# A change to a kernel

A Trainium2 kernel in raw Bass. Each change is traced through the code before it is run; then its result is given, and at the end why.

## The inputs

From the reference program:

~~~python
D_MODEL = 1024
BATCH = 1
SEQ = 1024
DEPTH = 1
DEC_BATCH = 1
DEC_SEQ = 32
PAST_LEN = 128
CHUNK = 64
HEAD_DIM = 64
CONV_DIM = 256
CONV_K = 3
FOX_HEADS = 8
FOX_DIM = FOX_HEADS * HEAD_DIM
MEM_HEADS = 4
MEM_DIM = MEM_HEADS * HEAD_DIM
N_MEM = 256
MIX_DIM = CONV_DIM + FOX_DIM + MEM_DIM
IN_COLS = 3 * CONV_DIM + 3 * FOX_DIM + FOX_HEADS + MEM_DIM
D_FF = 2816
Q_BLOCK = 128
EPS = 1e-6
F32 = jnp.float32
kernel_name = 'hybrid_streaming_conv_fox_memory_step'
_drawn_inputs = setup_inputs
def setup_inputs(seed: int = 0) -> dict:
    key = jax.random.key(seed)
    ks = jax.random.split(key, 32)
    def nrm(k, shape, scale=1.0):
        return jax.random.normal(k, shape, F32) * scale
    def gain(k, n):
        return 1.0 + 0.02 * jax.random.normal(k, (DEPTH, n), F32)
    return {
        'x_prompt': nrm(ks[0], (BATCH, SEQ, D_MODEL)),
        'x_sample': nrm(ks[1], (DEC_BATCH, DEC_SEQ, D_MODEL)),
        'cache_fox_k': nrm(ks[2], (DEPTH, DEC_BATCH, PAST_LEN, FOX_HEADS, HEAD_DIM)),
        'cache_fox_v': nrm(ks[3], (DEPTH, DEC_BATCH, PAST_LEN, FOX_HEADS, HEAD_DIM)),
        'cache_fox_logf': jax.nn.log_sigmoid(2.0 + nrm(ks[4], (DEPTH, DEC_BATCH, PAST_LEN, FOX_HEADS), 0.5)),
        'state_conv': nrm(ks[5], (DEPTH, DEC_BATCH, CONV_K - 1, CONV_DIM)),
        'cache_mem_k': nrm(ks[6], (DEPTH, DEC_BATCH, N_MEM, MEM_HEADS, HEAD_DIM)),
        'cache_mem_v': nrm(ks[7], (DEPTH, DEC_BATCH, N_MEM, MEM_HEADS, HEAD_DIM)),
        'mem_prompt': nrm(ks[8], (BATCH, N_MEM, D_MODEL)),
        'norm_ffn1': gain(ks[9], D_MODEL),
        'w_ffn1_gate': nrm(ks[10], (DEPTH, D_MODEL, D_FF), D_MODEL ** -0.5),
        'w_ffn1_up': nrm(ks[11], (DEPTH, D_MODEL, D_FF), D_MODEL ** -0.5),
        'w_ffn1_down': nrm(ks[12], (DEPTH, D_FF, D_MODEL), D_FF ** -0.5),
        'norm_mix': gain(ks[13], D_MODEL),
        'w_in': nrm(ks[14], (DEPTH, D_MODEL, IN_COLS), D_MODEL ** -0.5),
        'b_forget': 2.0 + nrm(ks[15], (DEPTH, FOX_HEADS), 0.5),
        'conv_w': nrm(ks[16], (DEPTH, CONV_K, CONV_DIM), CONV_K ** -0.5),
        'conv_b': nrm(ks[17], (DEPTH, CONV_DIM), 0.02),
        'q_norm_fox': gain(ks[18], HEAD_DIM),
        'k_norm_fox': gain(ks[19], HEAD_DIM),
        'q_norm_mem': gain(ks[20], HEAD_DIM),
        'k_norm_mem': gain(ks[21], HEAD_DIM),
        'norm_mem': gain(ks[22], D_MODEL),
        'w_mem_kv': nrm(ks[23], (DEPTH, D_MODEL, 2 * MEM_DIM), D_MODEL ** -0.5),
        'w_out': nrm(ks[24], (DEPTH, MIX_DIM, D_MODEL), MIX_DIM ** -0.5),
        'norm_ffn2': gain(ks[25], D_MODEL),
        'w_ffn2_gate': nrm(ks[26], (DEPTH, D_MODEL, D_FF), D_MODEL ** -0.5),
        'w_ffn2_up': nrm(ks[27], (DEPTH, D_MODEL, D_FF), D_MODEL ** -0.5),
        'w_ffn2_down': nrm(ks[28], (DEPTH, D_FF, D_MODEL), D_FF ** -0.5),
        'norm_final': gain(ks[29], D_MODEL),
    }
def setup_inputs(seed=0):
    import zlib
    import numpy as np
    out = dict(_drawn_inputs(seed))
    spreads = {}
    factors = {'cache_fox_logf': 33.176,
     'norm_ffn1': 4.687,
     'conv_b': 34.477,
     'q_norm_fox': 48.733,
     'k_norm_fox': 7.917,
     'q_norm_mem': 8.0,
     'k_norm_mem': 11.071,
     'norm_mem': 2.786,
     'norm_ffn2': 7.963,
     'norm_final': 8.569,
     'state_conv': 3.53}
    for name, (base, spread) in spreads.items():
        noise = np.random.default_rng([zlib.crc32(name.encode()), seed]).standard_normal(out[name].shape)
        drawn = base * np.exp(spread * noise) if base else spread * noise
        out[name] = __import__('jax').numpy.asarray(drawn.astype(out[name].dtype))
    for name, factor in factors.items():
        out[name] = (out[name] * factor).astype(out[name].dtype)
    return out
~~~

## The kernel

This version passes the check below. Parts that the changes do not touch are left out, as marked.

~~~python
import concourse.bass as bass
import concourse.mybir as mybir
from concourse.alu_op_type import AluOpType as ALU
from contextlib import ExitStack, nullcontext
F32 = mybir.dt.float32
F32R = mybir.dt.float32r
BF16 = mybir.dt.bfloat16
ACT = mybir.ActivationFunctionType
AX = mybir.AxisListType
P = 128
EPS = 1e-6
MASKED = -1e30
EXP_LN_SET = "natural_log_exp_and_others"
SILU_SET = "silu_and_others"
def hybrid_step(nc, i, o):
    D = i["x_prompt"].shape[2]
    SEQ = i["x_prompt"].shape[1]
    DEC = i["x_sample"].shape[1]
# ... lines 19 to 26 left out
    T = SEQ + DEC
# ... lines 28 to 45 left out
    with ctx:
        def sb(name, shape, dt=F32, scope=ctx):
            return scope.enter_context(nc.sbuf_tensor(name, shape, dt))
        def sem(name):
            return ctx.enter_context(nc.semaphore(name))
        PS = ctx.enter_context(nc.psum_tensor("banks", [P, 8 * 512], F32))
        def bank(b, n, rows=P):
            return PS[0:rows, 512 * b:512 * b + n]
# ... lines 54 to 127 left out
        mixf = sb("mix_f32", [P, T], F32, ms_)
# ... lines 129 to 148 left out
        wfh = sb("wf_hi", [P, KT, P], F32R, cs)
        wfl = sb("wf_lo", [P, KT, P], F32R, cs)
# ... lines 151 to 157 stand in the diff
        ck = sb("past_k", [P, 2, P], F32, xs)
        Q1 = sb("q_hi_lo", [P, PAIR, T], F32R, xs)
        Q2 = sb("q_hi_and_max", [P, PAIR, T], F32R, xs)
# ... lines 161 to 168 left out
        PRT = sb("probsT", [P, 4, 512], F32, xs)
        junk = sb("scores_minusF", [P, SEQ], F32, xs)
        nF = sb("minusF", [P, PAIR, KEYS], F32, xs)
        memtok1 = sb("mem_by_token", [P, D], F32, xs)
        xs.close()
# ... lines 174 to 187 left out
        memf = [b[:, 0:4 * NMEM].rearrange("p (k n) -> p k n", k=4) for b in (mixf, vT)]
# ... lines 189 to 202 left out
        FFN = semaphores("ffn", "gate_loaded up_loaded gate_sums up_sums gate_hi up_hi gate_lo up_lo gate_sums_lo "
                         "up_sums_lo gate_done up_done gate_m1 up_m1 gate_c up_c silu prod stored forms forms_hi forms_lo "
# ... lines 205 to 207 left out
        NORM = {1: semaphores("norm", "squares sums mean rough dve hi lo")}
        fg = semaphores("forget", "wloaded wsplit proj dve act past turned copied stored")
# ... lines 210 to 216 stand in the diff
        s_xkeep, s_xback = sem("x_kept"), sem("x_back")
        mp = semaphores("memprep", "loaded scaled act dve turned hi lo")
        fin = semaphores("final", "turned dve act gain stored_a stored_b stored_c")
        row_stored = (fin["stored_a"], fin["stored_b"], fin["stored_c"])
        ITER = {"conv": CONV // P, "fox": FOX // P, "mem": MEM // P}
        MIXER = [(k, it) for k in ("conv", "fox", "mem") for it in range(ITER[k])]
        ATTEND = MIXER[ITER["conv"]:ITER["conv"] + ITER["fox"]]
        NG = len(ATTEND)
        MEMV = ITER["conv"] + NG
# ... lines 226 to 238 left out
        PROJ = {"fox": [(x, b, c) for b, x in enumerate("qkv") for c in range(3)]}
        PBANK = {"fox": [0, 1, 2, 3, 4, 5, 0, 1, 7]}
        NORMED = {k: [n for n, u in enumerate(PROJ[k]) if u[0] != "v"] for k in PROJ}
        SUMS_IN = {"fox": {n: n - 1 for n in range(1, 7)}}
# ... lines 243 to 286 left out
        BLOCKS = {k: key_blocks(k) for k in FULL}
        PARTS = {k: [(n, u[0], u[6], DEC if u[4] == SEQ else 512, 512 * (u[4] // 512))
# ... lines 289 to 298 left out
        NPROJ = {k: len(PROJ[k]) for k in PROJ}
        NSQ = {k: len(NORMED[k]) for k in PROJ}
        NRM = {k: nrm_count(k, NSQ[k] - 1) for k in PROJ}
        NV = {"fox": 3}
        NTT = {k: len(TT[k]) for k in TT}
        NB = {k: len(BLOCKS[k]) for k in BLOCKS}
# ... lines 305 to 308 left out
        def half_rows(j):
            return slice(HD * j, HD * j + HD)
# ... lines 311 to 324 left out
        ROWS = [[(PT, j) for j in range(PAIR)]] + [[(t, j), (t + 1, j)] for j in range(PAIR) for t in range(0, PT, 2)]
        MEM_S = [4, 5]
        MEM_OUT = [[1, 2, 6, 2, 1, 6], [2, 1, 6, 0, 7, 6]]
        MB, MR = 12, len(ROWS)
# ... lines 329 to 335 left out
        def mem_block(p, n):
            x, e = divmod(n, 2)
            j, c = divmod(x, 3)
            q0, w = (512 * c, 512) if c < 2 else (SEQ, DEC)
            return x, j, MEM_KV * p + P * e + (NMEM if c == 2 else 0), 4 * p + e + (2 if c == 2 else 0), q0, w, e == 0
        def mem_rows(p, i):
# ... lines 342 to 352 stand in the diff
        CPIECES = [(0, CN, 0, 0), (CN, CN, 0, 1), (2 * CN, SEQ - 2 * CN, 0, 2), (SEQ, DEC, 2, 2)]
        CBANK = [[6, 4, 5, 7, 0, 1, 2, 3, 6], [4, 5, 6, 7, 0, 1, 2, 3, 4]]
# ... lines 355 to 366 left out
        OBANK = [3, 4, 5, 2, 1, 0, 7, 6]
        OLAST = [3, 2, 1, 0]
        def out_bank(c, d):
            return OLAST[d % 4] if c == 2 else OBANK[d]
# ... lines 371 to 387 left out
        def products(n):
            r = []
            for u in range(NU * n, NU * n + NU):
                zs = RUNS[u][2]
                for which in ("gate", "up"):
                    for x, z in enumerate(zs):
                        b0 = 3 * x if len(zs) == 2 or which == "gate" else 3
# ... lines 395 to 449 left out
        def _(sp):
# ... lines 451 to 648 left out
            def store_tokens(g):
# ... lines 650 to 655 left out
                sp.wait_ge(A["tcopied"], upto(NTT, g + 1))
                dst = o["fox_v_prompt"][0, 0].rearrange("(t p) h d -> p t (h d)", p=P)
                for j in range(PAIR):
                    sp.dma_start(dst[:, :, c + HD * j:c + HD * j + HD], VO[:, 0:PT, j, half_rows(j)])\
                      .then_inc(A["stored"], 16)
                    sample = o["fox_v_sample"][0, 0].rearrange("p h d -> p (h d)")
                    sp.dma_start(sample[:, c + HD * j:c + HD * j + HD], VO[0:DEC, PT, j, half_rows(j)])\
                      .then_inc(A["stored"], 16)
            def store_mem_tokens(p):
                c = p * P
                sp.wait_ge(A["tcopied"], mem(p, "tcopied", 1))
                dst = o["mem_k_prompt"][0, 0].rearrange("(t p) h d -> p t (h d)", p=P)
                sp.dma_start(dst[:, :, c:c + P], ktok[:, 2 * p:2 * p + 2, :]).then_inc(A["stored"], 16)
                sp.wait_ge(A["tcopied"], mem(p, "tcopied", 2))
                dst = o["mem_v_prompt"][0, 0].rearrange("(t p) h d -> p t (h d)", p=P)
                for j in range(PAIR):
                    sp.dma_start(dst[:, :, c + HD * j:c + HD * j + HD], VO[:, 4 * p:4 * p + 2, j, half_rows(j)])\
                      .then_inc(A["stored"], 16)
# ... lines 674 to 682 left out
            sp.dma_start(negF_rows, FN[:, :]).then_inc(fg["stored"], 16)
            sp.wait_ge(fg["stored"], 16)
# ... lines 685 to 687 left out
            with nc.allow_non_contiguous_dma(reason="8 columns"):
                sp.dma_start(o["fox_logf_prompt"][0, 0].rearrange("(t p) h -> p t h", p=P), ltok[:, 0:PT, :])\
                  .then_inc(fg["stored"], 16)
                sp.dma_start(o["fox_logf_sample"][0, 0], ltok[0:DEC, PT, :]).then_inc(fg["stored"], 16)
            for t in range(2):
                sp.dma_start(memtok[t], memory[:, t, :]).then_inc(mp["loaded"], 16)
            for g, (kind, it) in enumerate(ATTEND):
# ... lines 695 to 697 left out
                if g + 1 < NG:
                    load_minusF(g + 1)
                    load_cached(g + 1)
# ... lines 701 to 707 stand in the diff
            sp.wait_ge(W["lo"], 3 * len(MIXER))
            sp.wait_ge(A["proj"], mem(1, "proj", 2))
# ... lines 710 to 713 left out
            sp.wait_ge(MIX["stored"], 16 * MEMV)
            for x in range(2):
                sp.dma_start(hl[:, 3 * x:3 * x + 3, :].bitcast(F32), mix_rows[3 * x:3 * x + 3].rearrange("b p n -> p b n"))\
                  .then_inc(MIX[f"loaded{x}"], 16)
# ... lines 718 to 724 stand in the diff
            sp.wait_ge(OUT["lo"], 4)
            load_w_out(7)
            for p in range(2):
                sp.wait_ge(A["pv"], mem(p, "pv", MB))
                sp.wait_ge(A["stored"], mem(p, "stored", 48))
# ... lines 730 to 741 left out
            for n, done in enumerate(row_stored):
                sp.wait_ge(done, 16 * len(range(n, NT, 3)))
            sp.wait_ge(CONVS["stored"], 32 * ITER["conv"])
            sp.wait_ge(fg["stored"], 48)
# ... lines 746 to 852 left out
        def _(act):
# ... lines 854 to 968 left out
            def final_squares(r):
                tiles = FRUNS[r]
                for x, t in enumerate(tiles):
# ... lines 972 to 979 left out
                    act.activation(astg[0:n].rearrange("p a j n -> p (a j n)")[:, 0:D], bank(FBANK[t], D, n), ACT.Square,
                                   scale=float(D) ** -0.5, accum_out=f_cols(r, 0)[0:n, x:x + 1]).then_inc(fin["act"], 1)
# ... lines 982 to 1106 left out
            def conv_step(it):
                L = CONVS
                for p, (s, w, sh, c) in enumerate(CPIECES):
# ... lines 1110 to 1116 left out
                    act.activation(cacc[:, s:s + w], cin[:, s + sh + 2:s + sh + 2 + w], ACT.Identity,
                                   bias=cvw[:, 3, it:it + 1], scale=cvw[:, 2, it:it + 1]).then_inc(L["act"], 1)
# ... lines 1119 to 1122 left out
            def forget_log():
                act.wait_ge(fg["dve"], 4)
                act.activation(fe[:, :], fe[:, :], ACT.Exp, scale=-1.0).then_inc(fg["act"], 1)
                act.wait_ge(fg["act"], 1)
                act.activation(fe[:, :], fe[:, :], ACT.Ln, bias=onec[0:FH, 0:1]).then_inc(fg["act"], 1)
            def w_out_hi(b):
                act.wait_ge(OUT[f"loaded{b % 4}"], 32)
# ... lines 1130 to 1136 stand in the diff
                proj0, sq0, nrm0, tt0, b0 = (upto(n, g) for n in (NPROJ, NSQ, NRM, NTT, NB))
                def head_rough(m):
# ... lines 1139 to 1146 left out
                def k_hi(c):
# ... lines 1148 to 1151 left out
                    for j in range(PAIR):
                        act.activation(KS1[half_rows(j), j, s:s + w], kT[half_rows(j), s:s + w], ACT.Copy)\
                            .then_inc(A["khi"], 1)
                def q_hi(c):
                    s, w = CHUNKS[c]
                    act.wait_ge(A["nrm"], nrm0 + nrm_count(kind, c))
                    for q in (Q1, Q2):
                        for j in range(PAIR):
                            act.activation(q[half_rows(j), j, s:s + w], qT[half_rows(j), s:s + w], ACT.Copy)\
                                .then_inc(A["qhi"], 1)
                def tokens(q):
                    what, t0, nt, b, at = TT[kind][q]
                    act.wait_ge(A["tturned"], tt0 + max(x for x, y in enumerate(TT[kind]) if y[0] == what and y[3] == b) + 1)
                    n = tile_rows(kind, t0)
                    src = PS[0:n, 512 * b + at:512 * b + at + nt * P].rearrange("p (t n) -> p t n", t=nt)
                    if what == "k":
                        act.activation(ktok[0:n, t0:t0 + nt, :], src, ACT.Copy).then_inc(A["tcopied"], 1)
                        return
                    for j in range(PAIR):
                        mm = act.activation(VO[0:n, t0:t0 + nt, j, half_rows(j)], src[:, :, half_rows(j)], ACT.Copy)
                    mm.then_inc(A["tcopied"], 1)
                def maxima(x):
                    act.wait_ge(A["mturned"], 5 * g + x + 1)
                    if x == 0:
                        act.activation(Q2[HD:HD + 1, 0, SEQ:T], PS[HD:HD + 1, 512 * 2:512 * 2 + DEC], ACT.Copy,
                                       scale=-1.0)
                        act.activation(Q2[0:1, 1, SEQ:T], PS[0:1, 512 * 2 + DEC:512 * 2 + 2 * DEC], ACT.Copy,
                                       scale=-1.0).then_inc(A["mcopied"], 1)
# ... lines 1180 to 1182 left out
                    act.activation(Q2[r:r + 1, j, 512 * h:512 * h + 512], PS[r:r + 1, 512 * b:512 * b + 512], ACT.Copy,
                                   scale=-1.0).then_inc(A["mcopied"], 1)
                def exps(n):
                    j, kc, kr, vo, q0, w = BLOCKS[kind][n][0:6]
                    act.wait_ge(A["keyed"], b0 + n + 1)
                    if b0 + n >= 4:
                        act.wait_ge(A["pv"], b0 + n - 3)
                    dst = PRT[0:kr, (b0 + n) % 4, 0:w]
# ... lines 1191 to 1205 stand in the diff
                    act.activation(vT[:, s:s + w], bank(PBANK[kind][n], w), ACT.Copy).then_inc(A["vcopied"], 1)
                if g == 0:
                    forget_log()
                for n, (what, _, c) in enumerate(PROJ[kind]):
# ... lines 1210 to 1231 left out
                    if n == 7:
                        act.wait_ge(A["stored"], upto(NSTORED, g))
                        tokens(0)
                for q in range(1, 5):
                    tokens(q)
                for x in range(3):
# ... lines 1238 to 1244 stand in the diff
                        v_copy(8)
# ... lines 1246 to 1259 stand in the diff
                    if t:
                        act.wait_ge(mp["act"], t)
# ... lines 1262 to 1281 left out
            def mem_past(p):
                act.wait_ge(A["cturned"], mem(p, "cturned", 1))
                act.wait_ge(A["kdve"], 4 * upto(NKP, NG))
                s = MEM_KV * p + NMEM
                act.activation(kT[:, s:s + NMEM], bank(5 if p else 0, NMEM), ACT.Copy).then_inc(A["past"], 1)
            def mem_k_hi(p):
# ... lines 1288 to 1290 left out
                for j in range(PAIR):
                    act.activation(KS1[half_rows(j), j, s:s + w], kT[half_rows(j), s:s + w], ACT.Copy)\
                        .then_inc(A["khi"], 1)
            def mem_q_hi(p, c):
# ... lines 1295 to 1298 left out
                for q in MEM_Q[p]:
                    for j in range(PAIR):
                        act.activation(q[half_rows(j), j, s:s + w], qT[half_rows(j), s:s + w], ACT.Copy)\
                            .then_inc(A["qhi"], 1)
# ... lines 1303 to 1306 left out
            def mem_tokens(p):
                act.wait_ge(A["stored"], upto(NSTORED, NG))
                act.wait_ge(A["tturned"], mem(p, "tturned", 2 if p else 1))
                c = 512 if p else 512 * 3
                act.activation(ktok[:, 2 * p:2 * p + 2, :], PS[:, c:c + 2 * P].rearrange("p (t n) -> p t n", t=2),
                               ACT.Copy).then_inc(A["tcopied"], 1)
                act.wait_ge(A["tturned"], mem(p, "tturned", 2))
                c = 512 + 2 * P if p else 512 * 4
                src = PS[:, c:c + 2 * P].rearrange("p (t n) -> p t n", t=2)
                for j in range(PAIR):
                    mm = act.activation(VO[:, 4 * p:4 * p + 2, j, half_rows(j)], src[:, :, half_rows(j)], ACT.Copy)
                mm.then_inc(A["tcopied"], 1)
            def mem_maxima(p, x):
                Q2p, b = MEM_Q[p][1], 512 * TURN_BANK[p]
                act.wait_ge(A["mturned"], mem(p, "mturned", x + 1))
                if x == 0:
                    act.activation(Q2p[HD:HD + 1, 0, SEQ:T], PS[HD:HD + 1, b:b + DEC], ACT.Copy, scale=-1.0)
                    act.activation(Q2p[0:1, 1, SEQ:T], PS[0:1, b + DEC:b + 2 * DEC], ACT.Copy, scale=-1.0)\
                        .then_inc(A["mcopied"], 1)
# ... lines 1326 to 1328 left out
                act.activation(Q2p[r:r + 1, j, 512 * h:512 * h + 512], PS[r:r + 1, b:b + 512], ACT.Copy, scale=-1.0)\
                    .then_inc(A["mcopied"], 1)
            def mem_exps(p, n):
                w = mem_block(p, n)[5]
                act.wait_ge(A["keyed"], mem(p, "keyed", n + 1))
                if n >= 4:
                    act.wait_ge(A["pv"], mem(p, "pv", n - 3))
                elif p:
                    act.wait_ge(A["pv"], mem(0, "pv", MB - 3 + n))
# ... lines 1338 to 1356 stand in the diff
                mem_rough(0, 0)
                mem_squares(0, 1)
# ... lines 1359 to 1388 left out
                for n in range(MB):
                    mem_exps(0, n)
                    if n == 1:
# ... lines 1392 to 1411 stand in the diff
            for b in range(4, KT - 1):
# ... lines 1413 to 1415 left out
            ffn(1, lambda c: act.wait_ge(OUT["resid"], KT * min(c + 1, 3)),
                lambda: act.wait_ge(OUT["done"], 2 * KT + 5), lambda: None)
# ... lines 1418 to 1420 left out
        def _(dve):
# ... lines 1422 to 1427 left out
            def rstd(sem_, at, ms, r0, r):
                dve.scalar_tensor_tensor(r, ms, EPS, r0, ALU.add, ALU.mult).then_inc(sem_, 1)
                dve.wait_ge(sem_, at + 1)
                dve.scalar_tensor_tensor(r, r, -0.5, r0, ALU.mult, ALU.mult).then_inc(sem_, 1)
                dve.wait_ge(sem_, at + 2)
                dve.scalar_tensor_tensor(r, r, 1.5, r0, ALU.add, ALU.mult).then_inc(sem_, 1)
                dve.wait_ge(sem_, at + 3)
            def chunk_sums(n, c):
                N, w = NORM[n], CHUNKS[c][1]
                dve.wait_ge(N["squares"], c + 1)
                for st, half in enumerate((4, 2)):
                    if st:
                        dve.wait_ge(N["sums"], 3 * c + st)
                    dve.tensor_tensor(nsq[:, 0:half, 0:w], nsq[:, 0:half, 0:w], nsq[:, half:2 * half, 0:w],
                                      ALU.add).then_inc(N["sums"], 1)
# ... lines 1443 to 1445 left out
                dve.tensor_tensor(nsum[:, 0:w], nsq[:, 0, 0:w], nsq[:, 1, 0:w], ALU.add).then_inc(N["sums"], 1)
# ... lines 1447 to 1829 left out
            def attend(g):
                kind, it = ATTEND[g]
                proj0, sq0, nrm0, b0 = (upto(n, g) for n in (NPROJ, NSQ, NRM, NB))
# ... lines 1833 to 1835 left out
                def normed(m):
# ... lines 1837 to 1843 left out
                    for what, c0, p0, pn in pieces(kind, n):
                        b = 512 * PBANK[kind][n] + p0
                        dve.scalar_tensor_tensor(dst[what][:, c0:c0 + pn], PS[:, b:b + pn], gains[what],
                                                 hr[:, p0:p0 + pn], ALU.mult, ALU.mult).then_inc(A["nrm"], 1)
                def k_parts(c):
# ... lines 1849 to 1852 left out
                    for j in range(PAIR):
                        dve.tensor_copy(KS1[half_rows(1 - j), j, s:s + w], kT[half_rows(j), s:s + w])\
                           .then_inc(A["kdve"], 1)
                    for j in range(PAIR):
                        dve.wait_ge(A["khi"], 2 * upto(NKP, g) + 2 * c + j + 1)
                        r = half_rows(j)
                        dve.tensor_tensor(KS2[r, j, s:s + w], kT[r, s:s + w], KS1[r, j, s:s + w].bitcast(F32),
                                          ALU.subtract).then_inc(A["kdve"], 1)
                def q_lo(c):
                    s, w = CHUNKS[c]
                    for j in range(PAIR):
                        dve.wait_ge(A["qhi"], 12 * g + 4 * c + j + 1)
                        r = half_rows(j)
                        dve.tensor_tensor(Q1[half_rows(1 - j), j, s:s + w], qT[r, s:s + w],
                                          Q1[r, j, s:s + w].bitcast(F32), ALU.subtract).then_inc(A["qlo"], 1)
                def smax(n):
# ... lines 1869 to 1873 left out
                    dve.wait_ge(A["scores"], 18 * g + n + 1)
                    if 18 * g + n:
                        dve.wait_ge(A["smax"], 18 * g + n)
                    dve.tensor_tensor_reduce(junk[0:rows, 0:w], PS[0:rows, b:b + w], nF[0:rows, j, k0:k0 + w], 1.0,
                                             -3e38, ALU.add, ALU.max, m).then_inc(A["smax"], 1)
                def mixed(x):
# ... lines 1880 to 1896 stand in the diff
                    normed(m)
                    if g == 0 and m == 1:
# ... lines 1899 to 1909 left out
                for n in range(18):
                    smax(n)
                for x in range(6):
                    mixed(x)
            def memory_scaled():
                dve.wait_ge(mp["act"], 2)
                dve.tensor_scalar(tiny[:, 2:4], tiny[:, 0:2], 1.0 / D, None, ALU.mult).then_inc(mp["dve"], 1)
                dve.wait_ge(mp["act"], 4)
                rstd(mp["dve"], 1, tiny[:, 2:4], tiny[:, 14:16], tiny[:, 12:14])
                for t in range(2):
                    dve.tensor_scalar(memtok[t], memtok[t], tiny[:, 12 + t:13 + t], None, ALU.mult)\
                       .then_inc(mp["scaled"], 1)
            def mem_normed(p, m):
# ... lines 1923 to 1929 left out
                if what == "q":
                    if p:
                        dve.wait_ge(A["qhi"], mem(0, "qhi", 4 * c + 4))
# ... lines 1933 to 1935 left out
                dve.scalar_tensor_tensor(dst, bank(MEM_BANK[p][n], w), gains, hr[:, 0:w], ALU.mult, ALU.mult)\
                   .then_inc(A["nrm"], 1)
            def mem_k_parts(p):
# ... lines 1939 to 1941 left out
                for j in range(PAIR):
                    dve.tensor_copy(KS1[half_rows(1 - j), j, s:s + w], kT[half_rows(j), s:s + w])\
                       .then_inc(A["kdve"], 1)
                for j in range(PAIR):
                    dve.wait_ge(A["khi"], mem(p, "khi", j + 1))
                    r = half_rows(j)
                    dve.tensor_tensor(KS2[r, j, s:s + w], kT[r, s:s + w], KS1[r, j, s:s + w].bitcast(F32),
                                      ALU.subtract).then_inc(A["kdve"], 1)
            def mem_q_lo(p, c):
                s, w = CHUNKS[c]
                q = MEM_Q[p][0]
                for j in range(PAIR):
                    dve.wait_ge(A["qhi"], mem(p, "qhi", 4 * c + j + 1))
                    r = half_rows(j)
                    dve.tensor_tensor(q[half_rows(1 - j), j, s:s + w], qT[r, s:s + w], q[r, j, s:s + w].bitcast(F32),
                                      ALU.subtract).then_inc(A["qlo"], 1)
            def mem_smax(p, first, last):
                for i in range(first, last + 1):
                    rows = TILES[ROWS[i][0][0]][1]
                    b = 512 * mem_rows(p, i)
                    if p and i == 0:
                        dve.wait_ge(A["mturned"], mem(0, "mturned", 5))
                    dve.wait_ge(A["scores"], mem(p, "scores", i + 1))
                    dve.reduce_max(mcol[0:rows, HD + 2 * i:HD + 2 * i + 2],
                                   PS[0:rows, b:b + 2 * NMEM].rearrange("p (a n) -> p a n", a=2), axis=AX.X)\
                       .then_inc(A["smax"], 1)
            def mem_mixed(p, x):
# ... lines 1969 to 1984 stand in the diff
                dve.wait_ge(MIX["stored"], 16 * MEMV)
# ... lines 1986 to 2038 left out
        def _(pe):
# ... lines 2040 to 2080 left out
            def pair_product(n, which, u, s, z, b0, by_block, means):
                f = FFN
                G, D, C = GSLOT if which == "gate" else USLOT, f[f"{which}_done"], f[f"{which}_c"]
# ... lines 2084 to 2228 left out
            def attend(g):
                kind, it = ATTEND[g]
                proj0, sq0, nrm0, tt0, b0 = (upto(n, g) for n in (NPROJ, NSQ, NRM, NTT, NB))
                v = ITER["conv"] + g
                def head_sums(m):
# ... lines 2234 to 2236 left out
                    pe.wait_ge(A["squares"], sq0 + m + 1)
# ... lines 2238 to 2244 stand in the diff
                    pe.wait_ge(A["ck_loaded"], 16 * g + 16)
                    pe.wait_ge(A["nrm"], nrm0 + nrm_count(kind, 0))
                    pe.transpose(PS[:, 0:P], ck[:, 0, :], ident[:, :]).then_inc(A["cturned"], 1)
                def bank_free(n):
                    b = PBANK[kind][n]
                    if b in PBANK[kind][:n]:
                        pe.wait_ge(A["nrm"], nrm0 + nrm_count(kind, PBANK[kind].index(b)))
# ... lines 2252 to 2258 stand in the diff
                            pe.wait_ge(fg["dve"], 5)
                    elif g == 0 and n == 5:
# ... lines 2261 to 2269 left out
                def turn_tokens(q):
                    what, t0, nt, b, at = TT[kind][q]
                    if what == "k":
                        pe.wait_ge(A["nrm"], nrm0 + NRM["fox"])
# ... lines 2274 to 2279 left out
                    mm.then_inc(A["tturned"], 1)
                def scores(n):
# ... lines 2282 to 2285 left out
                    if n == 0:
                        pe.wait_ge(A["nrm"], nrm0 + NRM[kind])
                        pe.wait_ge(A["qhi"], 12 * g + 12)
                        pe.wait_ge(A["qlo"], 6 * g + 6)
# ... lines 2290 to 2293 left out
                    elif n in (2, 3):
                        pe.wait_ge(A["tcopied"], tt0 + n)
                    if unit_after(kind, n):
                        pe.wait_ge(A["smax"], 18 * g + unit_after(kind, n))
# ... lines 2298 to 2314 left out
                def turn_four(j, h):
                    if j:
# ... lines 2317 to 2319 left out
                        else:
                            pe.wait_ge(A["tcopied"], tt0 + NTT[kind])
                    elif h:
                        pe.wait_ge(A["tcopied"], tt0 + 1)
                        if g == 0:
                            pe.wait_ge(fg["copied"], 5)
                    else:
                        pe.wait_ge(A["mcopied"], 5 * g + 1)
                    for t in range(4):
                        mm = turn_max(2 + PT * j + 4 * h + t, (2, 3, 7, 7)[2 * j + h], t * P)
                    mm.then_inc(A["mturned"], 1)
                def keyed(n):
                    j, kc, kr, vo, q0, w, ob, oc, first, last, diag = BLOCKS[kind][n]
                    if n == 0:
                        pe.wait_ge(A["mcopied"], 5 * g + 3)
                        pe.wait_ge(A["kdve"], 4 * upto(NKP, g + 1))
                    elif n == len(FULL[kind]):
                        pe.wait_ge(A["mcopied"], 5 * g + 5)
                    if n >= 3:
                        pe.wait_ge(A["expd"], b0 + n - 2)
# ... lines 2340 to 2345 left out
                    mm.then_inc(A["keyed"], 1)
                def e_of(vo):
                    return 6 <= vo <= PT
                def last_v(steps):
                    s, w = span(kind, 8)
                    for k in steps:
                        if k == 0:
                            pe.wait_ge(A["smax"], 18 * g + 9)
# ... lines 2354 to 2356 left out
                def weigh(n):
                    j, kc, kr, vo, q0, w, ob, oc, first, last, diag = BLOCKS[kind][n]
                    pe.wait_ge(A["expd"], b0 + n + 1)
                    if n == 0:
                        pe.wait_ge(A["tcopied"], tt0 + 5)
                    elif e_of(vo):
                        pe.wait_ge(A["tcopied"], tt0 + 7)
# ... lines 2364 to 2370 stand in the diff
                    s, w = span(kind, n)
                    if n == 8:
# ... lines 2373 to 2385 left out
                scores(0)
                scores(1)
                turn_tokens(3)
                scores(2)
                scores(3)
                turn_tokens(4)
                scores(4)
                turn_max(0, 2, 0)
                turn_max(1, 2, DEC).then_inc(A["mturned"], 1)
                for n in range(5, 8):
                    scores(n)
                turn_four(0, 0)
                scores(8)
                scores(9)
# ... lines 2400 to 2402 left out
                for n in range(NB[kind] + 2):
                    if n < NB[kind]:
# ... lines 2405 to 2529 left out
            def mem_product(p, n):
                what, c = MEMP[p][n]
                s, w = mem_span(p, n)
                b = "qkv".index(what)
# ... lines 2534 to 2540 stand in the diff
                    pe.wait_ge(A["past"], mem(0, "past", 1))
                elif n in (2, 3):
                    pe.wait_ge(A["nrm"], mem(0, "nrm", 4 * n))
                elif n == 4:
                    pe.wait_ge(A["tcopied"], mem(0, "tcopied", 1))
# ... lines 2546 to 2549 left out
                for k in range(KT):
                    woven(p, n, k)
                    ks = slice(k * P, (k + 1) * P)
                    mm = split3(pe, bank(MEM_BANK[p][n], w), w_hi[:, ks], w_lo[:, ks], xh[:, k, s:s + w], xl[:, k, s:s + w],
# ... lines 2554 to 2560 stand in the diff
            def mem_keyed(p, n):
                x, j, kc, vo, q0, w, first = mem_block(p, n)
                if n == 0:
                    pe.wait_ge(A["mcopied"], mem(p, "mcopied", 3 if p else 5))
                    pe.wait_ge(A["kdve"], mem(p, "kdve", 4))
                elif p and n == 6:
                    pe.wait_ge(A["mcopied"], mem(p, "mcopied", 5))
                if n >= 2:
                    pe.wait_ge(A["expd"], mem(p, "expd", n - 1))
# ... lines 2570 to 2572 left out
                pe.matmul(dst, KS2[:, j, kc:kc + P], q2[:, j, q0:q0 + w], start=False, stop=True).then_inc(A["keyed"], 1)
            def mem_bank_free(p, x):
                if p == 0 and x < 3:
                    pe.wait_ge(A["nrm"], mem(1, "nrm", (8, 12, 12)[x]))
# ... lines 2577 to 2587 stand in the diff
                x, j, kc, vo, q0, w, first = mem_block(p, n)
                pe.wait_ge(A["expd"], mem(p, "expd", n + 1))
                if n == 0:
                    pe.wait_ge(A["tcopied"], mem(p, "tcopied", 2))
# ... lines 2592 to 2595 left out
                pe.matmul(bank(MEM_OUT[p][x], w), VO[:, vo, j, :], PRT[:, n % 4, 0:w], start=first, stop=not first)\
                  .then_inc(A["pv"], 1)
            def mem_pairs():
# ... lines 2599 to 2601 left out
                for n in range(MB + 2):
                    if n < MB:
# ... lines 2604 to 2612 left out
                for n in range(MB + 2):
                    if n < MB:
# ... lines 2615 to 2619 left out
            for g in range(NG):
                attend(g)
            mem_pairs()
            def out_product(c, d, ks):
                s, w = CHUNKS[c]
                if ks[0] == 0 and c == 1:
                    pe.wait_ge(OUT["resid"], d + 1)
# ... lines 2627 to 2633 stand in the diff
                        pe.wait_ge(MIX["lo"], k + 1)
                    h, l = (whi, wlo) if k < 4 else (woh, wol)
# ... lines 2636 to 2638 left out
                if ks[-1] == KT - 1:
                    mm.then_inc(OUT["done"], 1)
# ... lines 2641 to 2683 left out
~~~

## The check

Each version is built for the chip and then run in the instruction-level simulator with its race detector on. The run must end, and the outputs must be finite and agree with the reference within bounds. A version can fail by a data race, a semaphore race, a deadlock, NaN or inf, wrong values, a read of memory that it has not written, or a refusal by the build. The simulator fills memory that was never written with NaN and refuses most reads of bytes that still belong to an earlier tile.

## Change 1, to the kernel above

~~~diff
--- before.py
+++ after.py
@@ -151,7 +151,7 @@
         pastl = sb("past_logf", [P, FH], F32, cs)
         cs.close()
         xs = ExitStack()
-        lr = sb("sum_r0", [P, 512], F32, xs)
+        sb("beside_sums", [P, 512], F32, xs)
         lt = sb("sum_rs", [P, 512], F32, xs)
         mcol = sb("row_max", [P, HD + 20], F32, xs)
         kT = sb("kT", [P, KEYS], F32, xs)
@@ -210,7 +210,7 @@
         W = semaphores("w_mixer", "loaded hi lo")
         CONVS = semaphores("conv", "proj stored state_loaded act dve")
         A = semaphores("att", "ck_loaded cv_loaded minusF_loaded proj squares sums rough nrm vcopied cturned past khi kdve "
-                       "qhi qlo tturned tcopied scores smax mturned mcopied keyed expd pv rough_sum mixed stored")
+                       "qhi qlo tturned tcopied scores smax mturned mcopied keyed expd pv mixed stored")
         s_init = sem("attention_constants")
         MIX = semaphores("mix", "stored loaded0 loaded1 loaded2 hi hi_last lo")
         OUT = semaphores("w_out", "loaded0 loaded1 loaded2 loaded3 hi_early hi lo done resid")
@@ -342,11 +342,11 @@
             return ROW_BANK[p][i % len(ROW_BANK[p])]
         MEM_COUNT = dict(ck_loaded=16, cv_loaded=32, proj=5, squares=4, sums=4, rough=8, nrm=16, vcopied=1, cturned=1,
                          past=1, khi=2, kdve=4, qhi=12, qlo=6, tturned=2, tcopied=2, scores=MR, smax=MR, mturned=5,
-                         mcopied=5, keyed=MB, expd=MB, pv=MB, rough_sum=12, mixed=18, stored=48)
+                         mcopied=5, keyed=MB, expd=MB, pv=MB, mixed=12, stored=48)
         FOX_COUNT = dict(ck_loaded=16, cv_loaded=32, proj=NPROJ["fox"], squares=NSQ["fox"], sums=NSQ["fox"],
                          rough=2 * NSQ["fox"], nrm=NRM["fox"], vcopied=NV["fox"], cturned=1, past=1, khi=2 * NKP["fox"],
                          kdve=4 * NKP["fox"], qhi=12, qlo=6, tturned=NTT["fox"], tcopied=NTT["fox"], scores=18, smax=18,
-                         mturned=5, mcopied=5, keyed=NB["fox"], expd=NB["fox"], pv=NB["fox"], rough_sum=12, mixed=18,
+                         mturned=5, mcopied=5, keyed=NB["fox"], expd=NB["fox"], pv=NB["fox"], mixed=12,
                          stored=NSTORED["fox"])
         def mem(p, name, n):
             return NG * FOX_COUNT[name] + p * MEM_COUNT[name] + n
@@ -701,7 +701,7 @@
                 else:
                     load_mixer(MEMV + 1)
                     load_mem_cached(0)
-                sp.wait_ge(A["mixed"], 18 * g + 18)
+                sp.wait_ge(A["mixed"], 12 * g + 12)
                 store_mix(v)
             load_mem_cached(1)
             store_mem_tokens(0)
@@ -718,7 +718,7 @@
             for b in range(4, 7):
                 sp.wait_ge(OUT["lo"], b - 3)
                 load_w_out(b)
-            sp.wait_ge(A["mixed"], mem(0, "mixed", 18))
+            sp.wait_ge(A["mixed"], mem(0, "mixed", 12))
             store_mix(MEMV)
             sp.wait_ge(MIX["stored"], 16 * MEMV + 16)
             sp.dma_start(hl[:, MEMV, :].bitcast(F32), mix_rows[MEMV]).then_inc(MIX["loaded2"], 16)
@@ -1130,7 +1130,7 @@
                 act.wait_ge(A["pv"], mem(1, "pv", MB))
                 act.activation(woh[:, b - 4, :], raw[:, b - 4, :], ACT.Copy).then_inc(OUT["hi"], 1)
             def last_mix_hi():
-                act.wait_ge(A["mixed"], mem(1, "mixed", 18))
+                act.wait_ge(A["mixed"], mem(1, "mixed", 12))
                 act.activation(hh[:, KT - 1, :], mixf[:, :], ACT.Copy).then_inc(MIX["hi_last"], 1)
             def attend(g):
                 kind, it = ATTEND[g]
@@ -1191,15 +1191,6 @@
                     src = bank(SBANK[n % 3], w, kr)
                     act.activation(dst, src, ACT.Exp, bias=Ftok[0:kr, vo, it * PAIR + j:it * PAIR + j + 1])\
                         .then_inc(A["expd"], 1)
-                def sum_rough(x):
-                    n, j, b, w, s = PARTS[kind][x]
-                    r = half_rows(1 - j)
-                    act.wait_ge(A["pv"], b0 + n + 1)
-                    act.wait_ge(A["mixed"], 18 * g + 3 * x)
-                    at = 2 * (6 * g + x)
-                    act.activation(lr[r, 0:w], bank(b, w)[r], ACT.Ln).then_inc(A["rough_sum"], 1)
-                    act.wait_ge(A["rough_sum"], at + 1)
-                    act.activation(lr[r, 0:w], lr[r, 0:w], ACT.Exp, scale=-1.0).then_inc(A["rough_sum"], 1)
                 def v_copy(n):
                     s, w = span(kind, n)
                     act.wait_ge(A["proj"], proj0 + n + 1)
@@ -1238,7 +1229,6 @@
                     maxima(x)
                 if g == 0:
                     act.wait_ge(fg["copied"], 5)
-                done = 0
                 for n in range(NB[kind]):
                     exps(n)
                     if n == max(V_BEHIND):
@@ -1246,14 +1236,9 @@
                     if n == V_TURNED:
                         tokens(5)
                         tokens(6)
-                    if done < 6 and n >= PARTS[kind][done][0] + 3:
-                        sum_rough(done)
-                        done += 1
                     for h in range(2):
                         if n == TURN2[kind][h]:
                             maxima(3 + h)
-                for x in range(done, 6):
-                    sum_rough(x)
             def memory_rough():
                 act.wait_ge(mp["loaded"], 32)
                 for t in range(2):
@@ -1338,19 +1323,6 @@
                 else:
                     act.wait_ge(A["pv"], upto(NB, NG))
                 act.activation(PRT[:, n % 4, 0:w], bank(MEM_S[n % 2], w), ACT.Exp).then_inc(A["expd"], 1)
-            def mem_sum_rough(p, x):
-                w = mem_block(p, 2 * x)[5]
-                r = half_rows(1 - x // 3)
-                act.wait_ge(A["pv"], mem(p, "pv", 2 * x + 2))
-                if x:
-                    act.wait_ge(A["mixed"], mem(p, "mixed", 3 * x))
-                elif p:
-                    act.wait_ge(A["mixed"], mem(0, "mixed", 18))
-                else:
-                    act.wait_ge(A["mixed"], 18 * NG)
-                act.activation(lr[r, 0:w], bank(MEM_OUT[p][x], w)[r], ACT.Ln).then_inc(A["rough_sum"], 1)
-                act.wait_ge(A["rough_sum"], mem(p, "rough_sum", 2 * x + 1))
-                act.activation(lr[r, 0:w], lr[r, 0:w], ACT.Exp, scale=-1.0).then_inc(A["rough_sum"], 1)
             def mem_pairs():
                 memory_rough()
                 mem_squares(0, 0)
@@ -1392,20 +1364,12 @@
                         mem_rough(1, 3)
                     if n in (2, 3):
                         mem_q_hi(1, n - 1)
-                    if n in (4, 6, 8, 10):
-                        mem_sum_rough(0, n // 2 - 2)
                     if n in (8, 10, 11):
                         mem_maxima(1, (8, 10, 11).index(n))
-                mem_sum_rough(0, 4)
-                mem_sum_rough(0, 5)
                 for n in range(MB):
                     mem_exps(1, n)
                     if n in (1, 3):
                         mem_maxima(1, 3 + n // 2)
-                    if n in (4, 6, 8, 10):
-                        mem_sum_rough(1, n // 2 - 2)
-                mem_sum_rough(1, 4)
-                mem_sum_rough(1, 5)
             for g in range(NG):
                 attend(g)
             mem_pairs()
@@ -1880,17 +1844,12 @@
                     n, j, b, w, s = PARTS[kind][x]
                     r, l = half_rows(j), half_rows(1 - j)
                     b = 512 * b
-                    at = 18 * g + 3 * x
-                    dve.wait_ge(A["rough_sum"], 2 * (6 * g + x) + 2)
-                    dve.tensor_tensor(lt[l, 0:w], PS[l, b:b + w], lr[l, 0:w], ALU.mult).then_inc(A["mixed"], 1)
-                    dve.wait_ge(A["mixed"], at + 1)
-                    dve.scalar_tensor_tensor(lt[r, 0:w], lt[l, 0:w], -2.0, lr[l, 0:w], ALU.add, ALU.mult)\
-                       .then_inc(A["mixed"], 1)
-                    dve.wait_ge(A["mixed"], at + 2)
+                    dve.wait_ge(A["pv"], b0 + n + 1)
+                    dve.reciprocal(lt[r, 0:w], PS[l, b:b + w]).then_inc(A["mixed"], 1)
+                    dve.wait_ge(A["mixed"], 2 * (6 * g + x) + 1)
                     if x == 0:
                         dve.wait_ge(MIX["stored"], 16 * (ITER["conv"] + g))
-                    dve.scalar_tensor_tensor(mixf[r, s:s + w], PS[r, b:b + w], -1.0, lt[r, 0:w], ALU.mult, ALU.mult)\
-                       .then_inc(A["mixed"], 1)
+                    dve.tensor_tensor(mixf[r, s:s + w], PS[r, b:b + w], lt[r, 0:w], ALU.mult).then_inc(A["mixed"], 1)
                 if g == 0:
                     forget_sums()
                 for m in range(NSQ[kind]):
@@ -1969,16 +1928,12 @@
                 _, j, _, _, s, w, _ = mem_block(p, 2 * x)
                 r, l = half_rows(j), half_rows(1 - j)
                 b = 512 * MEM_OUT[p][x]
-                dve.wait_ge(A["rough_sum"], mem(p, "rough_sum", 2 * x + 2))
-                dve.tensor_tensor(lt[l, 0:w], PS[l, b:b + w], lr[l, 0:w], ALU.mult).then_inc(A["mixed"], 1)
-                dve.wait_ge(A["mixed"], mem(p, "mixed", 3 * x + 1))
-                dve.scalar_tensor_tensor(lt[r, 0:w], lt[l, 0:w], -2.0, lr[l, 0:w], ALU.add, ALU.mult)\
-                   .then_inc(A["mixed"], 1)
-                dve.wait_ge(A["mixed"], mem(p, "mixed", 3 * x + 2))
+                dve.wait_ge(A["pv"], mem(p, "pv", 2 * x + 2))
+                dve.reciprocal(lt[r, 0:w], PS[l, b:b + w]).then_inc(A["mixed"], 1)
+                dve.wait_ge(A["mixed"], mem(p, "mixed", 2 * x + 1))
                 if x == 0:
                     dve.wait_ge(MIX["stored"], 16 * (MEMV + p))
-                dve.scalar_tensor_tensor(mixf[r, s:s + w], PS[r, b:b + w], -1.0, lt[r, 0:w], ALU.mult, ALU.mult)\
-                   .then_inc(A["mixed"], 1)
+                dve.tensor_tensor(mixf[r, s:s + w], PS[r, b:b + w], lt[r, 0:w], ALU.mult).then_inc(A["mixed"], 1)
             def mem_pairs():
                 memory_scaled()
                 mem_normed(0, 0)
@@ -2238,7 +2193,7 @@
                     if m >= 2:
                         pe.wait_ge(A["nrm"], nrm0 + nrm_count(kind, m - 2))
                     elif g and m == 1:
-                        pe.wait_ge(A["mixed"], 18 * (g - 1) + 9)
+                        pe.wait_ge(A["mixed"], 12 * (g - 1) + 6)
                     pe.matmul(bank(6 + m % 2, w), onesH[:, :], hsq[:, m % 2, 0:w], start=True, stop=True)\
                       .then_inc(A["sums"], 1)
                 def turn_past():
@@ -2252,7 +2207,7 @@
                         if b == 0:
                             pe.wait_ge(A["past"], g + 1)
                     elif g and b in (0, 1, 4, 5):
-                        pe.wait_ge(A["mixed"], 18 * (g - 1) + {0: 12, 1: 6, 4: 15, 5: 18}[b])
+                        pe.wait_ge(A["mixed"], 12 * (g - 1) + {0: 8, 1: 4, 4: 10, 5: 12}[b])
                     elif g == 0 and n < 5:
                         consumed(ITER["conv"] - 1, 4 + n)
                         if n == 1:
@@ -2364,7 +2319,7 @@
                     if q0 == SEQ and first:
                         pe.wait_ge(A["cv_loaded"], 32 * g + 32)
                         if j:
-                            pe.wait_ge(A["mixed"], 18 * g + 3)
+                            pe.wait_ge(A["mixed"], 12 * g + 2)
                     pe.matmul(PS[:, 512 * ob + oc:512 * ob + oc + w], VO[0:kr, vo, j, :], PRT[0:kr, (b0 + n) % 4, 0:w],
                               start=first, stop=last, skip_group_check=True).then_inc(A["pv"], 1)
                 for n, (what, b, c) in enumerate(PROJ[kind]):
@@ -2534,7 +2489,7 @@
                 v = MEMV + p
                 pe.wait_ge(W["lo"], 3 * v + (min(n, 2) if p else b) + 1)
                 if p == 0 and n < 2:
-                    pe.wait_ge(A["mixed"], 18 * (NG - 1) + (6 if n else 12))
+                    pe.wait_ge(A["mixed"], 12 * (NG - 1) + (4 if n else 8))
                 elif p == 0:
                     pe.wait_ge(mp["dve"], 6)
                 elif n == 1:
@@ -2554,7 +2509,7 @@
                                 k == 0, k == KT - 1)
                 mm.then_inc(A["proj"], 1)
                 if (p, n) == (0, 1):
-                    pe.wait_ge(A["mixed"], 18 * NG)
+                    pe.wait_ge(A["mixed"], 12 * NG)
                     turn_memory()
                 if (p, n) == (0, 3):
                     mem_turn_past(0)
@@ -2577,11 +2532,11 @@
                     if x == 0:
                         pe.wait_ge(A["tcopied"], mem(1, "tcopied", 2))
                 elif p == 0:
-                    pe.wait_ge(A["mixed"], mem(0, "mixed", (6, 3, 9)[x - 3]))
+                    pe.wait_ge(A["mixed"], mem(0, "mixed", (4, 2, 6)[x - 3]))
                 elif x < 3:
-                    pe.wait_ge(A["mixed"], mem(0, "mixed", (12, 15, 18)[x]))
+                    pe.wait_ge(A["mixed"], mem(0, "mixed", (8, 10, 12)[x]))
                 elif x == 5:
-                    pe.wait_ge(A["mixed"], mem(1, "mixed", 9))
+                    pe.wait_ge(A["mixed"], mem(1, "mixed", 6))
                 else:
                     pe.wait_ge(A["smax"], mem(1, "smax", MR))
             def mem_weigh(p, n):
@@ -2627,7 +2582,7 @@
                 elif ks[0] == 0 and c == 2:
                     pe.wait_ge(OUT["resid"], KT + OBANK.index(OLAST[d]) + 1 if d < 4 else KT * 2 + d % 4 + 1)
                 elif ks[0] == 0 and OBANK[d] in (0, 1, 2, 6, 7):
-                    pe.wait_ge(A["mixed"], mem(1, "mixed", {0: 12, 1: 6, 2: 3, 6: 18, 7: 15}[OBANK[d]]))
+                    pe.wait_ge(A["mixed"], mem(1, "mixed", {0: 8, 1: 4, 2: 2, 6: 12, 7: 10}[OBANK[d]]))
                 for k in ks:
                     if c == 0:
                         pe.wait_ge(OUT["lo"], k + 1)
~~~

### Trace

1. The hunks, in order.
 - Tensor `lr` becomes the unnamed `beside_sums`, [P, 512] F32, in `xs`.
 - Semaphore `rough_sum` goes.
 - `mixed` counts go 18 to 12 in `MEM_COUNT` and `FOX_COUNT`.
 - SP waits on `mixed` use 12g + 12 and mem(0, 12).
 - ACT `last_mix_hi` uses mem(1, 12).
 - ACT `sum_rough`, its calls and `done` go.
 - ACT `mem_sum_rough` and its calls go.
 - DVE `mixed(x)` and `mem_mixed` become a `reciprocal` into `lt` and a `tensor_tensor` into `mixf`.
 - PE waits are rescaled in `head_sums`, `bank_free`, `weigh`, `mem_product`, `mem_bank_free` and `out_product`.

2. Layout. `beside_sums` has the same shape, type and scope as `lr`, so `lt`, `mcol`, `kT` and all later `xs` tensors keep their addresses. Nothing writes or reads it in the printed code. Dropping one semaphore frees one. Whether an omitted line still names `lr` or `rough_sum` cannot be seen; every printed use is gone.

3. Arithmetic. The old code formed y = exp(-ln s), then (s*y - 2)*y = -(2 - s*y)*y, then -1 times PS times that: value divided by s. The new code forms 1/s and multiplies by PS[r]. The sign is positive in both. The row maximum is subtracted inside the scores, so s stays well above zero and the reciprocal is finite. No Newton step is needed, since VectorE's reciprocal is not the table guess it replaces.

4. Operands. `dve.reciprocal(lt[r, 0:w], PS[l, b:b + w])` reads PSUM partitions of one half and writes SBUF in the other. The old second operation already moved from `lt[l]` to `lt[r]`, with the same starts 0 and 64. The product takes one PSUM and one SBUF input; the Trainium skill's PSUM page allows at most one tensor input from PSUM. Both dtypes are fp32. `w` is 512 or 32, the same as before. `lt[r, 0:w]` is written by the reciprocal and read in exactly that range.

5. Does the reader see a finished reciprocal? For g = 0, x = 0 the reciprocal raises `mixed` to 1 and the wait is 2*0 + 1 = 1. At g = 1, x = 2 there were 12 + 4 = 16 increments; the reciprocal makes 17 and the wait is 2*(6 + 2) + 1 = 17. At g = 3, x = 5 the wait is 2*23 + 1 = 47 and the product makes 48 = 12*4. For memory p = 0, x = 0 the wait is 48 + 1; for p = 1, x = 5 it is 48 + 12 + 11 = 71, and the product makes 72. The read after write on `lt` is always covered.

6. Is `lt` overwritten too soon? Formerly ACT waited for the previous part before a new guess. Now the reciprocal of x + 1 may be issued right behind the product of x, both on `lt` when j is the same. That is a write after a read on VectorE. The queue is strict FIFO and the skill's VectorE page says a following operation starts after the pipe empties; its stale-data warning concerns a read after a write. The write after write on `lt` is ordered through the wait in step 5, which precedes the next reciprocal.

7. Is the PSUM sum complete? `sum_rough` waited for `pv` at b0 + n + 1; DVE now waits for the same count, with n from `PARTS`. In memory the wait is mem(p, 2x + 2): x = 0 gives 2, after blocks 0 and 1; x = 5 gives 12 = MB. Each matches the `first`/`not first` pair.

8. Bank reuse, fox. Finished part k is now 2k + 2. Bank 1: 6 to 4 (part 1). Bank 0: 12 to 8 (part 3). Bank 4: 15 to 10. Bank 5: 18 to 12. `head_sums` with m = 1: 9 to 6 (part 2). `weigh` with j: 3 to 2 (part 0). `mem_product`: 6/12 to 4/8. All are whole parts, so the PE cannot write while the product still reads.

9. Bank reuse, memory. `MEM_OUT[0]` is 1, 2, 6, 2, 1, 6. Part 3 (bank 2) needs part 1 done: 4. Part 4 (bank 1) needs part 0: 2. Part 5 (bank 6) needs part 2: 6. These are (4, 2, 6). For p = 1, banks 2, 1, 6 were last used by parts 3, 4, 5: 8, 10, 12. Its part 5 needs its part 2: 6. `out_product` on `MEM_OUT[1]` = 2, 1, 6, 0, 7, 6: bank 2 at 2, 1 at 4, 0 at 8, 7 at 10, 6 at 12. All agree.

10. What did ACT lose with its `pv` and `mixed` waits? In the next group `tokens` writes `VO`, which the old group's `weigh` reads. It still waits for `tturned` of the new group, raised by PE after those matmuls; the skill says matmuls complete in program order. `q_hi` and `k_hi` overwrite what `keyed` read, and `exps` waited for every `keyed`. `exps` on `PRT` keeps its own `pv` wait, b0 + n - 3.

11. Memory stage on ACT: `mem_exps(0, n)` for n < 4 waits for `pv` at upto(NB, NG) itself, and p = 1, n = 0 waits for pv(0, 9), whose slot 0 was read by block 8. `memory_rough` now follows the last `exps` without the full `pv` wait. Its output operand lies in the omitted lines; if it were `PRT`, the last `weigh` would be exposed. The printed code does not say so, and nothing rests on it.

12. After memory: ACT's w_out piece 4 waits for pv(1, MB). Could `woh` meet `lt`? Even before, ACT ran on after its last guess without waiting for part 5's use of `lt`, so that overlap was never protected by the removed lines. `last_mix_hi` waits for the full 12.

13. What did DVE lose by skipping ACT? The last `pv` needs `expd`, `tcopied` tt0 + 7 and, through `keyed`, `mcopied` 5g + 5, so ACT's work of the group is behind it. DVE now waits directly for the `pv` count that `sum_rough` waited for, so no cycle is added. SP's 12g + 12 is met by the last product, and `mixf` reuse keeps the `MIX["stored"]` wait at x = 0.

14. Weighing. All printed thresholds scale exactly and no printed buffer loses its guard. The riskiest new access is the back-to-back overwrite of `lt[r]`, closed by VectorE's in-order queue and the wait after each reciprocal. The residue is an omitted ACT operand in `memory_rough`. The forecast is a pass, with a data race as the next most likely outcome.

Verdict before the run: it passes the check (chance of passing: 77 in 100).

### Result

The version failed with a data race.

~~~text
RaceCondition: Single-core race (core 0)
WRITE(sum_rs) without proper synchronization with prior op READ(sum_rs) which is DVE instruction #898, but this WRITE is only synchronized with DVE instructions through #897.
Prior Instruction I-8005 : DVE TensorTensor wait:S[mix_stored]>=32 out=[dt.float32@mix_f32_set:[[1056, 64], [1, 512]]] in=[dt.float32@banks_set:[[4096, 64], [1, 512]], dt.float32@sum_rs_set:[[512, 64], [1, 512]]] op=AluOpType.mult  update:S[att_mixed]++1
Current Instruction I-8007 : DVE Reciprocal wait:S[att_pv]>=12 out=[dt.float32@sum_rs_set:[[512, 64], [1, 512]]] in=[dt.float32@banks_set+262656:[[4096, 64], [1, 512]]]  update:S[att_mixed]++1
~~~

## Trying a fix

Step 6 names this pair but wrongly calls queue order enough. At g = 0 the prior `TensorTensor`, DVE #898, is the product of `mixed(0)`: its `mix_stored` wait is 16 * 2 = 32, and it reads `sum_rs`, which is `lt`. The current `Reciprocal`, with `att_pv` at 12, belongs to `mixed(1)` and writes the same 64 partitions. DVE is known finished only through #897, the first reciprocal, by the wait at `mixed` 1. The product's increment to 2 is awaited by nobody on DVE, because the change removed ACT's `mixed` wait at 18 * g + 3 * x together with `sum_rough`. A repair can make each reciprocal wait for the previous product: count 2 * (6 * g + x), which at x = 0 also covers the previous group. `mem_mixed` has the same slip and can wait for mem(p, "mixed", 2 * x). Waiting on DVE itself keeps the shortened path without ACT.

~~~diff
--- before.py
+++ after.py
@@ -1846,4 +1846,5 @@
                     b = 512 * b
                     dve.wait_ge(A["pv"], b0 + n + 1)
+                    dve.wait_ge(A["mixed"], 2 * (6 * g + x))
                     dve.reciprocal(lt[r, 0:w], PS[l, b:b + w]).then_inc(A["mixed"], 1)
                     dve.wait_ge(A["mixed"], 2 * (6 * g + x) + 1)
@@ -1930,4 +1931,5 @@
                 b = 512 * MEM_OUT[p][x]
                 dve.wait_ge(A["pv"], mem(p, "pv", 2 * x + 2))
+                dve.wait_ge(A["mixed"], mem(p, "mixed", 2 * x))
                 dve.reciprocal(lt[r, 0:w], PS[l, b:b + w]).then_inc(A["mixed"], 1)
                 dve.wait_ge(A["mixed"], mem(p, "mixed", 2 * x + 1))
~~~

Every reciprocal now follows the completed previous product, across parts, groups and both memory pairs. The awaited counts are exactly those DVE has already issued, such as 2 for the second part and 48 for the first memory part, so no wait can deadlock. No buffer changes. The remaining risk is a hidden race where ACT lost its waits, likely in `memory_rough` or the w_out overlay; a pass is still favoured. Chance of passing: 82 in 100.

The patched version passed the check.

The run confirms that the two waits on `mixed` close the reported race and that no other fault stops the check; the patched version was not run on a chip. It puts in the order that the race detector demands. By the VectorE model named below, a chip would hold the reciprocal behind the product even without the wait. In `mem_mixed` at x = 3 `lt` changes half, so there `lt` does not need the wait. No run tested the `mem_mixed` hunk alone. "awaited by nobody on DVE" is too strong: the wait for 3 counts it, but after the write. The forecast's `memory_rough` and w_out risk guessed at left-out lines.

## Why change 1 failed

By the message, order within VectorE's queue does not count as synchronisation: a write over bytes that an earlier VectorE instruction reads needs a wait, its own engine's or one reached through another engine's, or an explicit drain, that shows that the reader has finished.

The old kernel had such a chain. `sum_rough` waited for the earlier product and DVE waited for `rough_sum`, so the product was finished through ACT. `mem_sum_rough` did the same in the memory stage.

Only the checker should object. In the Trainium skill's VectorE model an instruction whose first PSUM input starts in another quadrant than the last one read is held until all earlier ones finish; here the product reads at partition 0 and the reciprocal at 64. Not run on a chip.

The trace in hindsight. Step 6 went wrong. It found the exact pair, "both on `lt` when j is the same", and closed it with "The queue is strict FIFO and the skill's VectorE page says a following operation starts after the pipe empties". It took queue order for the semaphore order that the check demands, and left out that page's own qualification that a next operation that is not held starts earlier.

The code showed the gap: in the failing version only `dve.wait_ge(A["pv"], b0 + n + 1)` stands between the product of x and the next write of `lt[r, 0:w]` within a group, and the next `mixed` wait comes after that write. The same kernel waits on `A["smax"]` between two DVE writes of `junk`, a sign that same-engine reuse is guarded by hand. The patched version gives `lt` a guard of the same kind.

Step 14's "no printed buffer loses its guard" is false for the same reason, and so is its claim that the overwrite of `lt[r]` is "closed by VectorE's in-order queue and the wait after each reciprocal": that wait comes after the overwrite. The omitted operand in `memory_rough` that step 14 kept as a residue gave no fault in the run of the patched version. The counts in steps 5, 7, 8 and 9 recount correctly.

To carry over. When a change removes another engine's step between two operations of one engine on a scratch buffer, check that a wait that shows the earlier reader finished, directly or through another engine, or an explicit drain, still comes before the next write. By this message, queue order alone between two VectorE instructions does not satisfy the race detector.
